# A change to a kernel

A Trainium2 kernel in Tile. Each change is traced through the code before it is run; then its result is given, and at the end why.

## The inputs

From the reference program:

~~~python
D_MODEL = 1024
BATCH = 1
SEQ = 256
DEPTH = 2
GRID_W = 64
CTX_LEN = 256
CHUNK = 64
N_MIXERS = 2
RET_HEADS = 4
RET_QK = D_MODEL
RET_V = 2 * D_MODEL
RET_DK = RET_QK // RET_HEADS
RET_DV = RET_V // RET_HEADS
RET_IN = 2 * RET_QK + 2 * RET_V
GLA_HEADS = 4
GLA_K = D_MODEL // 2
GLA_V = D_MODEL
GLA_DK = GLA_K // GLA_HEADS
GLA_DV = GLA_V // GLA_HEADS
GLA_GATE_RANK = 16
GLA_TAU = 16.0
GLA_IN = 2 * GLA_K + 2 * GLA_V + 2 * GLA_GATE_RANK
D_FF = ((8 * D_MODEL // 3 + 255) // 256) * 256
N_EXPERTS = 8
TOP_K = 2
D_FF_EXPERT = 7 * D_MODEL // 2
ROPE_BASE = 10000.0
EPS = 1e-6
N_RET = (DEPTH + 1) // 2
N_GLA = DEPTH // 2
kernel_name = 'hybrid_retention_gla_moe_prefix_dit'
_drawn_inputs = setup_inputs
def setup_inputs(seed: int = 0) -> dict:
    key = jax.random.key(seed)
    keys = iter(jax.random.split(key, 32))
    f32 = jnp.float32
    d = D_MODEL
    def nrm(shape, scale):
        return jax.random.normal(next(keys), shape, f32) * scale
    base_decay = jnp.log(-jnp.log1p(-(2.0 ** (-5.0 - jnp.arange(RET_HEADS, dtype=f32)))))
    return {
        'x': nrm((BATCH, SEQ, d), 1.0),
        'c': nrm((BATCH, d), 1.0),
        'ctx': nrm((BATCH, CTX_LEN, d), 1.0),
        'c_ctx': nrm((d,), 1.0),
        'ada_w': nrm((DEPTH, d, 6 * d), 0.5 * d ** -0.5),
        'ada_b': nrm((DEPTH, 6 * d), 0.02),
        'norm_mix_g': 1.0 + nrm((DEPTH, d), 0.02),
        'norm_ffn_g': 1.0 + nrm((DEPTH, d), 0.02),
        'final_g': 1.0 + nrm((d,), 0.02),
        'ret_w_in': nrm((N_RET, d, RET_IN), d ** -0.5),
        'ret_log_decay': base_decay[None, None, :] + nrm((N_RET, 2, RET_HEADS), 0.1),
        'ret_gn_w': 1.0 + nrm((N_RET, RET_V), 0.02),
        'ret_gn_b': nrm((N_RET, RET_V), 0.02),
        'ret_w_out': nrm((N_RET, RET_V, d), RET_V ** -0.5),
        'gla_w_in': nrm((N_GLA, d, GLA_IN), d ** -0.5),
        'gla_w_gate_up': nrm((N_GLA, 2, GLA_GATE_RANK, GLA_K), GLA_GATE_RANK ** -0.5),
        'gla_b_gate': nrm((N_GLA, 2, GLA_K), 0.1),
        'gla_norm_g': 1.0 + nrm((N_GLA, GLA_V), 0.02),
        'gla_w_out': nrm((N_GLA, GLA_V, d), GLA_V ** -0.5),
        'ffn_w_gate': nrm((N_RET, d, D_FF), d ** -0.5),
        'ffn_w_up': nrm((N_RET, d, D_FF), d ** -0.5),
        'ffn_w_down': nrm((N_RET, D_FF, d), D_FF ** -0.5),
        'moe_w_router': nrm((N_GLA, d, N_EXPERTS), d ** -0.5),
        'moe_w_gate': nrm((N_GLA, N_EXPERTS, d, D_FF_EXPERT), d ** -0.5),
        'moe_w_up': nrm((N_GLA, N_EXPERTS, d, D_FF_EXPERT), d ** -0.5),
        'moe_w_down': nrm((N_GLA, N_EXPERTS, D_FF_EXPERT, d), D_FF_EXPERT ** -0.5),
    }
def setup_inputs(seed=0):
    import zlib
    import numpy as np
    out = dict(_drawn_inputs(seed))
    spreads = {}
    factors = {'norm_mix_g': 3.826,
     'norm_ffn_g': 4.301,
     'final_g': 3.003,
     'ret_gn_w': 8.0,
     'ret_gn_b': 8.0,
     'gla_b_gate': 5.438,
     'gla_norm_g': 8.0}
    for name, (base, spread) in spreads.items():
        noise = np.random.default_rng([zlib.crc32(name.encode()), seed]).standard_normal(out[name].shape)
        drawn = base * np.exp(spread * noise) if base else spread * noise
        out[name] = jnp.asarray(drawn.astype(out[name].dtype))
    for name, factor in factors.items():
        out[name] = (out[name] * factor).astype(out[name].dtype)
    return out
~~~

## The kernel

This version passes the check below. Parts that the changes do not touch are left out, as marked.

~~~python
from contextlib import ExitStack
from itertools import chain, cycle
import concourse.bass as bass
import concourse.tile as tile
from concourse import mybir
from concourse._compat import with_exitstack
F32 = mybir.dt.float32
F32R = mybir.dt.float32r
AF = mybir.ActivationFunctionType
OP = mybir.AluOpType
P = 128
D = 1024
KT = D // P
# ... lines 14 to 16 left out
BUFS = {"raw": 4, "wlo": 3, "whi": 3}
STREAMS = ((0, slice(256, 512)), (1, slice(0, 256)))
@with_exitstack
def tile_hybrid(ctx: ExitStack, tc: tile.TileContext, a, out):
    nc = tc.nc
    cp = ctx.enter_context(tc.tile_pool(name="cp", bufs=1))
    wp = ctx.enter_context(tc.tile_pool(name="wp", bufs=3))
    state = {"pieces": 2}
    def held(ends=None):
        order = ExitStack()
        for ins in state.get("hold", ()) if ends is None else ends:
            order.enter_context(tc.issue_after(ins))
        return order
    def slot(kind, dt=F32R):
        where = next(state["plan"][kind]) if "plan" in state else "a"
# ... lines 32 to 36 left out
    def wraw(src, cuts=None):
        k = src.shape[1]
        v = slot("raw", F32)[:, :k * src.shape[2]].rearrange("p (k n) -> p k n", k=k)
        with held(state.get("queue", ())):
            for ns in cuts or (slice(0, src.shape[2]),):
                i = nc.sync.dma_start(v[:, :, ns], src[:, :, ns])
        if "queue" in state:
            state["queue"] = [i.ins]
        return v
    def wsplit(src, lo_engine=nc.vector, cuts=None):
        if state.get("ready"):
            return state["ready"].pop(0)
        raw = wraw(src, cuts)
        k, n = src.shape[1:]
        hi, lo = (slot(kind)[:, :k * n].rearrange("p (k n) -> p k n", k=k) for kind in ("whi", "wlo"))
        with held():
            step = k // state["pieces"]
            for ns in cuts or (slice(0, n),):
                for ks in (slice(i, i + step) for i in range(0, k, step)):
                    state["split"] = nc.scalar.copy(hi[:, ks, ns], raw[:, ks, ns])
                    state["lost"] = lo_engine.tensor_tensor(lo[:, ks, ns], raw[:, ks, ns], hi[:, ks, ns].bitcast(F32), OP.subtract)
        return hi, lo
    def rows(w, r0, nr, c0, ncol):
        return w[r0:r0 + nr, c0:c0 + ncol].rearrange("(k p) n -> p k n", p=P)
    def mm3(ps, lh, ll, rh, rl, first, last):
        nc.tensor.matmul(ps, lh, rh, start=first, stop=False)
        nc.tensor.matmul(ps, lh, rl, start=False, stop=False)
        nc.tensor.matmul(ps, ll, rh, start=False, stop=last)
    tp = ctx.enter_context(tc.tile_pool(name="tp", bufs=3))
    pro = ExitStack()
    pr = pro.enter_context(tc.tile_pool(name="pr", bufs=1, reuse_waits="tile"))
    tokens = [pr.tile([P, 2, D], F32, name=n) for n in ("tok_ctx", "tok_lat")]
    base = cp.tile([P, 257], F32, name="base")
    junk = pr.tile([P, D], F32, name="junk")
# ... lines 71 to 85 left out
    nc.scalar.dma_start(ld, a["ret_log_decay"][0].unsqueeze(0).to_broadcast([P, 2, 4]))
    ident = base[:, 0:128]
    fold = base[:, 128:256]
    one = cp.tile([P, 1], F32, name="one")
    nc.vector.memset(one, 1.0)
    ones = one.to_broadcast([P, P])
    inv = cp.tile([P, 1], F32, name="inv")
    nc.vector.memset(inv, 1.0 / D)
    epsc = cp.tile([P, 1], F32, name="epsc")
    nc.vector.memset(epsc, EPS)
    act = ExitStack()
    ap = act.enter_context(tc.tile_pool(name="ap", bufs=1, side="right", reuse_waits="tile"))
    xs = [ap.tile([P, KT, 256], F32, tag=f"x{i}", name=f"x{i}") for i in range(2)]
    hh = ap.tile([P, KT, NTOK], F32R, name="hh")
    hl = ap.tile([P, KT, NTOK], F32R, tag="hl", name="hl")
    vecT = cp.tile([P, 128], F32, name="vecT")
    wrt = cp.tile([P, KT, 8], F32, name="wrt")
    adabT = cp.tile([P, 96], F32, name="adabT")
    cT = cp.tile([P, KT, 32], F32, name="cT")
    nc.vector.memset(cT, 0.0)
# ... lines 106 to 117 stand in the diff
    def ada_cols(layer, c0, n):
        ada_flush()
        ps = new_ps("psada")
        raw = wraw(rows(a["ada_w"][layer], 0, D, c0, n))
        for k in range(KT):
            g = 32 * (k % 4)
            nc.tensor.matmul(ps[g:g + 32, :n], cT[:, k, :], raw[:, k, :], start=k < 4, stop=k >= 4)
        ada_end(layer, c0, n, ps)
    def ada_chunk(layer, c):
        ada_flush()
        ps = new_ps("psada")
        for hf in range(2):
            raw = (state.get("ada_raw") or [ada_raw(layer, c, hf)]).pop(0)
            for k in range(4):
                nc.tensor.matmul(ps[32 * k:32 * k + 32, :], cT[:, hf * 4 + k, :], raw[:, k, :],
                                 start=hf == 0, stop=hf == 1)
        ada_end(layer, c * 512, 512, ps)
    def ada_end(layer, c0, n, ps):
        part = tp.tile([P, NTOK], F32, tag="sq", bufs=2, name="part")[:, :n]
        nc.vector.transpose(part, ps[:, :n])
# ... lines 138 to 156 stand in the diff
            self.adder = nc.gpsimd
        def square(self, kt):
            if kt == 0:
                self.acc = tp.tile([P, 256], F32, tag="acc", name="acc", bufs=2)
            sq = self.acc if kt == 0 else tp.tile([P, 256], F32, tag="half", name="sq")
            self.squared = nc.scalar.activation(sq, xs[self.s][:, kt, :], AF.Square).ins
            if kt == KT - 1:
                self.sq = sq
            elif kt:
                self.adder.tensor_tensor(self.acc, self.acc, sq, OP.add)
        def stat(self):
            self.root(self.mean(), 1.0)
        def mean(self):
            ps = new_ps("psms")
            for i in range(2):
                for t in (self.acc, self.sq):
                    self.meant = nc.tensor.matmul(ps[:, i:i + 1], t[:, i * 128:i * 128 + 128], inv,
                                                  start=t is self.acc, stop=t is self.sq).ins
            return ps[:, 0:2]
        def root(self, mean, scale):
            w = tp.tile([P, 8], F32, tag="rs", name="rs", bufs=2)
            m, t, r, u = (w[:, 2 * i:2 * i + 2] for i in range(4))
            nc.vector.tensor_scalar(m, mean, scale, EPS, OP.mult, OP.add)
# ... lines 180 to 183 left out
            nc.vector.tensor_scalar(u, u, -0.5, 1.5, OP.mult, OP.add)
            nc.vector.tensor_tensor(r, r, u, OP.mult)
            dg = tp.tile([P, 256], F32, tag="half", name="dg")
# ... lines 187 to 190 left out
        def spread(self):
            ps = new_ps("psr")[:, 0:256]
            nc.tensor.matmul(ps, ones, self.dg, start=True, stop=True)
            self.r = tp.tile([P, 256], F32, tag="rstd", name="rstd", bufs=2)
            nc.scalar.copy(self.r, ps)
        def apply(self, *kts):
            s, sl = self.s, self.sl
            A = self.A() if callable(self.A) else self.A
            for kt in kts:
                tmp = tp.tile([P, 256], F32, tag="half", name="tmp")
                B = mods[self.layer][:, self.which * 24 + kt, s:s + 1]
                nc.vector.scalar_tensor_tensor(tmp, xs[s][:, kt, :], A[:, kt, s:s + 1], self.r, OP.mult, OP.mult)
                nc.scalar.activation(hh[:, kt, sl], tmp, AF.Identity, bias=B)
                nc.vector.scalar_tensor_tensor(hl[:, kt, sl], tmp, B, hh[:, kt, sl].bitcast(F32), OP.add, OP.subtract)
# ... lines 205 to 210 left out
    class Boundary:
        def __init__(self, layer, which, base_col, order):
            A = []
            def get():
                if not A:
                    A.append(gain(layer, which, base_col))
                return A[0]
            self.order = order
            self.first, self.second = (Norm(layer, which, get, st) for st in order)
# ... lines 220 to 240 left out
    def add_gated(mt, ps, layer, which, streams, off=0):
        for s, sl in streams:
            g = mods[layer][:, which * 24 + 16 + mt, s:s + 1]
            i = nc.vector.scalar_tensor_tensor(xs[s][:, mt, :], ps[:, sl.start - off:sl.stop - off], g, xs[s][:, mt, :],
                                               OP.mult, OP.add)
            state["added"] = i.ins
    with ExitStack() as ph:
        p0 = ExitStack()
        state["pp"] = p0.enter_context(tc.tile_pool(name="pp", bufs=8, space=bass.MemoryType.PSUM))
        state["banks"] = 8
        ps = new_ps("psv")
        nc.tensor.transpose(ps[:, :16], vec[0:16, :], ident[:16, :16])
        for s in range(2):
            nc.scalar.activation(cT[:, :, s], ps[:, 8 * s:8 * s + 8], AF.Silu)
        norms = []
        for st, t in zip(STREAMS[::-1], tokens):
            ss = tp.tile([P, 2], F32, tag="ss", name="ss", bufs=2)
# ... lines 258 to 260 left out
            norms[-1].root(ss, 1.0 / D)
# ... lines 262 to 269 left out
        def vectors():
            ps = new_ps("psv2")
            nc.tensor.transpose(ps[:, 128:224], adab, ident[:96, :96])
            nc.scalar.copy(adabT, ps[:, 128:224])
            nc.tensor.transpose(ps[:, 0:128], vec, ident)
            nc.scalar.copy(vecT, ps[:, 0:128])
        A = cp.tile([P, KT, 2], F32, name="A00")
        for n in norms:
            n.A = A
        def modulate(q):
            ada_flush()
            gain(0, 0, 16, A, slice(2 * q, 2 * q + 2))
# ... lines 282 to 291 left out
        retention(tc, nc, a, locals(), new_ps, wsplit, wraw, rows, mm3, add_gated, ada_chunk)
        edge2 = Boundary(1, 0, 24, STREAMS)
        ffn(tc, nc, a, locals(), new_ps, wsplit, rows, mm3, add_gated)
        tail = gla(tc, nc, a, locals(), new_ps, wsplit, rows, mm3, add_gated)
        moe(tc, nc, a, out, locals(), new_ps, wsplit, rows, mm3)
        act.close()
def run(steps):
    for _ in steps:
        pass
def weave(a, b, na, nb):
    i = j = 0
    a_on = b_on = True
    while a_on or b_on:
        if a_on and (not b_on or i * nb <= j * na):
            i += 1
            a_on = next(a, StopIteration) is not StopIteration
        else:
            j += 1
            b_on = next(b, StopIteration) is not StopIteration
def retention(tc, nc, a, env, new_ps, wsplit, wraw, rows, mm3, add_gated, ada_chunk):
    hh, hl, vecT, ident, cp, tp, epsc = (env[k] for k in ("hh", "hl", "vecT", "ident", "cp", "tp", "epsc"))
    w_in = a["ret_w_in"][0]
    w_out = a["ret_w_out"][0]
    with ExitStack() as ph:
# ... lines 316 to 318 left out
        def mask(h):
            tab = wraw(a["k_ret"])
            dm = rp.tile([P, 384], F32, tag="dm", name="dm")
            cm = rp.tile([P, 384], F32, tag="cm", name="cm")
            e = [tp.tile([P, NTOK], F32, tag="sq", bufs=2, name=f"e{i}")[:, :384] for i in range(2)]
# ... lines 324 to 328 left out
            nc.gpsimd.tensor_tensor(dm, e[0], e[1], OP.add)
            e = [tp.tile([P, NTOK], F32, tag="sq", bufs=2, name=f"x{i}")[:, :384] for i in range(2)]
# ... lines 331 to 334 left out
            nc.gpsimd.tensor_tensor(cm, e[0], e[1], OP.add)
# ... lines 336 to 340 left out
            nc.vector.tensor_sub(lo, src, hi.bitcast(F32))
        def pair(shape, tag):
            return [rp.tile([P] + shape, F32R, tag=tag + n, name=tag + n) for n in "hl"]
        def qk_proj(h):
            res = []
            for which, c0 in (("q", h * 256), ("k", 3072 + h * 256)):
                wh, wl = wsplit(rows(w_in, 0, D, c0, 256))
                th, tl = pair([2, NTOK], which)
                for dt in range(2):
                    ps = new_ps()
# ... lines 351 to 356 stand in the diff
                    src = ps[:, 256:512].rearrange("p (r c) -> p r c", r=4)
                    cos, sin = (rope[:, i, 0:4].unsqueeze(2) if dt == 0 else rope[:, i, 4:68].unsqueeze(1) for i in range(2))
                    cos, sin = (x.to_broadcast([P, 4, 64]) for x in (cos, sin))
                    nc.scalar.copy(sw[0:64], src[64:128])
                    nc.scalar.copy(sw[64:128], src[0:64])
                    nc.vector.tensor_tensor(t, src, cos, OP.mult)
                    nc.vector.tensor_tensor(sw, sw, sin, OP.mult)
                    nc.vector.tensor_tensor(t, t, sw, OP.add)
                    split(t, *(x[:, dt, 256:512].rearrange("p (r c) -> p r c", r=4) for x in (th, tl)))
                res.append((th, tl))
            return res
        def scores(q, k, dm, cm):
            pc, pl = pair([2, NTOK], "pc"), pair([2, 256], "pl")
            for jt in range(2):
                js = slice(jt * 128, jt * 128 + 128)
                m0 = 128 - 128 * jt
                for own, dst, ks, qs in ((cm, pc, js, slice(0, 512)),
                                         (None, pl, slice(256 + jt * 128, 384 + jt * 128), slice(256, 512))):
                    ps = new_ps()[:, 0:qs.stop - qs.start]
                    for dt in range(2):
                        mm3(ps, k[0][:, dt, ks], k[1][:, dt, ks], q[0][:, dt, qs], q[1][:, dt, qs], dt == 0, dt == 1)
                    t = tp.tile([P, NTOK], F32, tag="sq", bufs=2, name="t")[:, 0:qs.stop - qs.start]
                    nc.vector.tensor_tensor(t[:, 0:256], ps[:, 0:256], dm[:, m0:m0 + 256], OP.mult)
                    if own is not None:
                        nc.vector.tensor_tensor(t[:, 256:512], ps[:, 256:512], own[:, m0:m0 + 256], OP.mult)
                    split(t, dst[0][:, jt, :], dst[1][:, jt, :])
            return pc, pl
        def v_steps(h, v, n=2):
            pss = [new_ps() for _ in range(4)]
            step = KT // n
            for kt in range(KT):
                k = kt % step
                if k == 0:
                    wh, wl = wsplit(rows(w_in, kt * 128, step * 128, 4096 + h * 512, 512))
# ... lines 391 to 396 stand in the diff
        def new_v():
            return pair([4, 512], "v")
        def v_proj(h):
            v = new_v()
            for _ in v_steps(h, v):
                pass
            return v
        def pv(pc, pl, v):
            o = [rp.tile([P, 4, 256], F32, tag="o", name="o", bufs=2) for _ in range(2)]
            for tt in range(4):
# ... lines 407 to 410 left out
                for n, (ph, plo, j) in enumerate(src):
# ... lines 412 to 421 left out
                nc.vector.scalar_tensor_tensor(u, var, EPS, r, OP.add, OP.mult)
                nc.vector.tensor_tensor(u, u, r, OP.mult)
                nc.vector.tensor_scalar(u, u, -0.5, 1.5, OP.mult, OP.add)
                nc.vector.tensor_tensor(r, r, u, OP.mult)
                for n in range(2):
                    nc.vector.tensor_scalar(o[n][:, tt, :], ps[:, n * 256:n * 256 + 256], mv[:, 0:1], r,
                                            OP.subtract, OP.mult)
            return o
        def g_proj(h):
            g = [rp.tile([P, NTOK], F32, tag="g", name="g", bufs=4) for _ in range(4)]
            for hf in range(2):
                wh, wl = wsplit(rows(w_in, 0, D, 1024 + h * 512 + hf * 256, 256))
                for m in range(2):
                    ps = new_ps()
# ... lines 436 to 441 stand in the diff
            oh, ol = [], []
            for ft in range(4):
                ps = new_ps()
                fs = slice(ft % 2 * 128, ft % 2 * 128 + 128)
                for tt in range(4):
                    nc.tensor.transpose(ps[:, tt * 128:tt * 128 + 128], o[ft // 2][:, tt, fs], ident)
                u = tp.tile([P, NTOK], F32, tag="sq", bufs=2, name="u")
                i = h * 4 + ft
                nc.scalar.activation(u, ps, AF.Identity, bias=vecT[:, 64 + i:65 + i], scale=vecT[:, 48 + i:49 + i])
# ... lines 451 to 458 left out
        def out_proj(h, oh, ol):
            ws = [wsplit(rows(w_out, h * 512, 512, nh * 512, 512)) for nh in range(2)]
            parts = [STREAMS] if h < 3 else [STREAMS[1:], STREAMS[:1]]
            for n, part in enumerate(parts):
                cols = slice(min(sl.start for _, sl in part), max(sl.stop for _, sl in part))
                for mt in range(KT):
                    ps = new_ps()
                    ms = slice(mt % 4 * 128, mt % 4 * 128 + 128)
                    wh, wl = ws[mt // 4]
# ... lines 468 to 473 stand in the diff
        v = new_v()
        steps = v_steps(0, v, 4)
        for q in range(4):
            env["modulate"](q)
            next(steps)
            next(steps)
            if q < 3:
                env["ada_cols"](0, 256 * q + 256, 256)
                env["ada_cols"](0, 1280 + 256 * q, 256)
        for _ in steps:
            pass
        nc.sync.dma_start(rope, a["k_rope"])
        lg = rp.tile([P, 2, 4], F32, name="lg")
        nc.scalar.activation(lg, ld, AF.Exp)
        nc.vector.tensor_scalar(lg, lg, -1.0, None, OP.mult)
        lg256 = rp.tile([P, 2, 4], F32, name="lg256")
        nc.vector.tensor_scalar(lg256, lg, 256.0, None, OP.mult)
# ... lines 491 to 516 stand in the diff
    hh, hl, tp = (env[k] for k in ("hh", "hl", "tp"))
    wg, wu, wd = (a["ffn_w_" + n][0] for n in ("gate", "up", "down"))
    with ExitStack() as ph:
        fp = ph.enter_context(tc.tile_pool(name="fp", bufs=2, reuse_waits="tile"))
        nc.sync.dma_start(env["wrt"], a["moe_w_router"][0].rearrange("(k p) e -> p k e", p=P))
        def up(c):
            ws = [wsplit(rows(w, 0, D, c * 256, 256)) for w in (wg, wu)]
            ah = fp.tile([P, 2, NTOK], F32R, tag="ah", name="ah")
            al = fp.tile([P, 2, NTOK], F32R, tag="al", name="al")
            banks = [[new_ps(), new_ps()] for _ in range(2)]
            for part, cols in enumerate([slice(0, 256), slice(256, 512)] if c == 0 else [slice(0, 512)]):
                ts = [tp.tile([P, NTOK], F32, tag="sq", bufs=2, name="t")[:, cols] for _ in range(2)]
                for n, (wh, wl) in enumerate(ws):
                    for m in range(2):
                        ms = slice(m * 128, m * 128 + 128)
                        ps, t = banks[n][m][:, cols], ts[m]
# ... lines 533 to 538 stand in the diff
                            nc.scalar.activation(t, ps, AF.Silu)
                        else:
                            nc.vector.tensor_tensor(t, t, ps, OP.mult)
                            nc.scalar.copy(ah[:, m, cols], t)
                            nc.vector.tensor_sub(al[:, m, cols], t, ah[:, m, cols].bitcast(F32))
            return ah, al
        def down(cs, acts):
            ws = [wsplit(rows(wd, c * 256, 256, 0, D)) for c in cs]
            last = len(cs) > 1
            for n, part in enumerate([[st] for st in env["edge2"].order] if last else [STREAMS]):
                cols = slice(min(sl.start for _, sl in part), max(sl.stop for _, sl in part))
                for mt in range(KT):
                    ps = new_ps()
                    ms = slice(mt * 128, mt * 128 + 128)
                    k = 2 * len(cs)
                    for ft in range(k):
                        wh, wl = ws[ft // 2]
# ... lines 556 to 561 stand in the diff
        prev = None
        n = DFF // 256
        for c in range(n):
# ... lines 565 to 574 stand in the diff
    hh, hl, tp, vecT, ident, epsc = (env[k] for k in ("hh", "hl", "tp", "vecT", "ident", "epsc"))
    w_in, w_out = a["gla_w_in"][0], a["gla_w_out"][0]
    lat = slice(256, 512)
    H = 4
    with ExitStack() as ph:
        gp = ph.enter_context(tc.tile_pool(name="gp", bufs=1, reuse_waits="tile"))
        masks = gp.tile([P, 7, 128], mybir.dt.uint8, name="masks")
        q, kl, kc = (gp.tile([P, H, 256], F32, name=n) for n in ("q", "kl", "kc"))
        L = gp.tile([P, 2, H, 514], F32, name="L")
        b, c, sf, pb = L[:, 0, :, 257:513], L[:, 1, :, 257:513], L[:, 0, :, 1:257], L[:, 1, :, 0:256]
# ... lines 585 to 589 left out
        slot = env["slot"]("raw", F32)
# ... lines 591 to 595 left out
        for d in range(2):
            for g in (0, 32, 64):
                nc.gpsimd.dma_start(wup[g + 16 * d:g + 16 * d + 16, d, :], a["gla_w_gate_up"][0, d])
            nc.gpsimd.dma_start(wup[96:98, d, :], a["gla_b_gate"][0, d:d + 1, :].to_broadcast([2, 512]))
        def gates(cols, at):
            zs = []
            for d in range(2):
                own = L[:, d, :, at[d]:at[d] + 256]
                for p in range(2):
# ... lines 605 to 608 left out
                    zs.append((own[:, 2 * p:2 * p + 2], ps.rearrange("p (h n) -> p h n", h=2)))
                    nc.scalar.activation(*zs[-1], AF.Abs)
            for f, k in ((AF.Exp, dict(scale=-1.0)), (AF.Ln, dict(bias=1.0))):
                for d in range(2):
                    own = L[:, d, :, at[d]:at[d] + 256]
                    nc.scalar.activation(own, own, f, **k)
            for own, z in zs:
                nc.vector.scalar_tensor_tensor(own, z, 0.0, own, OP.min, OP.subtract)
        def k_proj(ws, dst, cols, after=None):
            for p, (wh, wl) in enumerate(ws):
                ps = new_ps()
                for m in range(2):
# ... lines 621 to 626 left out
                    yield
                nc.scalar.copy(dst[:, 2 * p:2 * p + 2, :].rearrange("p h t -> p (h t)"), ps)
        def q_proj(p):
            wh, wl = wsplit(rows(w_in, 0, D, p * 256, 256))
            ps = new_ps()
            for m in range(2):
# ... lines 633 to 636 left out
                yield
# ... lines 638 to 642 left out
        def scan(t, back):
            t = t[:, ::-1] if back else t
            nc.vector.tensor_tensor_scan(t, one, t, 0.0, OP.mult, OP.add)
# ... lines 646 to 649 left out
        def cumulate_context():
            for d, t in enumerate((sf, pb)):
# ... lines 652 to 654 left out
                yield
        def scores(p, res):
# ... lines 657 to 668 left out
            for lv, s in enumerate((128, 64, 32, 16, 8, 4, 2, 1)):
# ... lines 670 to 675 left out
                bm = B[:, :, :, 0, s - 1:s].to_broadcast([P, 2, n, s])
                cm = C[:, :, :, 1, 0:1].to_broadcast([P, 2, n, s])
# ... lines 678 to 683 left out
                yield
# ... lines 685 to 693 left out
                else:
                    nc.vector.copy_predicated(pd.rearrange("p h j t -> p (h j) t"),
                                              masks[:, lv - 1, :].unsqueeze(1).to_broadcast([P, 4, 128]),
# ... lines 697 to 699 left out
            if p == 0:
                yield from cumulate_context()
            yield
# ... lines 703 to 711 left out
        def v_proj(p, res):
# ... lines 713 to 716 left out
            pss = [new_ps() for _ in range(4)]
            for hf in range(2):
                wh, wl = wsplit(rows(w_in, hf * 512, 512, 2048 + p * 512, 512))
                for k in range(4):
# ... lines 721 to 724 left out
                    yield
            for tt in range(4):
                nc.scalar.copy(v[:, tt, :], pss[tt])
        def r_proj(p, res):
            r = rr[:, 4 * p:4 * p + 4, :]
            res.append(r)
            for hf in range(2):
                wh, wl = wsplit(rows(w_in, 0, D, 512 + p * 512 + hf * 256, 256))
                ps = new_ps()
                for m in range(2):
# ... lines 735 to 738 left out
                    yield
                nc.scalar.copy(r[:, 2 * hf:2 * hf + 2, :], ps.rearrange("p (m t) -> p m t", m=2))
        def pv(p, pd, po, pc, v):
            os = [t[:, 2 * p:2 * p + 2, :] for t in (q, kl)]
            ss = gc.tile([P, 4], F32, tag="ss", name="ss", bufs=2)
            for it in range(2):
                ps = new_ps()
                ts = slice(it * 128, it * 128 + 128)
                for h in range(2):
                    src = [(pc[:, h, jt, ts], jt) for jt in range(2)]
                    src += [((pd if jt == it else po)[:, h, jt, :], 2 + jt) for jt in range(2)]
                    for n, (l, j) in enumerate(src):
                        nc.tensor.matmul(ps[:, h * 256:h * 256 + 256], l, v[:, j, h * 256:h * 256 + 256],
                                         start=n == 0, stop=n == 3)
                for h in range(2):
                    nc.scalar.copy(os[it][:, h, :], ps[:, h * 256:h * 256 + 256])
                    sq = tp.tile([P, 256], F32, tag="half", name="sq")
# ... lines 756 to 758 left out
        def normed(os, ss):
# ... lines 760 to 762 left out
            nc.vector.tensor_scalar(ss, ss, 1.0 / 256.0, EPS, OP.mult, OP.add)
# ... lines 764 to 768 left out
            nc.vector.tensor_scalar(u, u, -0.5, 1.5, OP.mult, OP.add)
            nc.vector.tensor_tensor(r, r, u, OP.mult)
            for it in range(2):
                nc.vector.tensor_tensor(os[it], os[it], r[:, 2 * it:2 * it + 2].unsqueeze(2).to_broadcast([P, 2, 256]), OP.mult)
            return os
        def gated(p, o, r):
# ... lines 775 to 777 left out
            for h in range(2):
                ps = new_ps()
                u = tp.tile([P, NTOK], F32, tag="sq", bufs=2, name="u")
                for m in range(2):
# ... lines 782 to 786 left out
                    nc.vector.scalar_tensor_tensor(u[:, m * 256:m * 256 + 256], ps[:, m * 256:m * 256 + 256],
                                                   vecT[:, i:i + 1], r[:, ft, :], OP.mult, OP.mult)
# ... lines 789 to 792 left out
        def out_weights(p):
            return [wsplit(rows(w_out, p * 512, 512, nh * 512, 512)) for nh in range(2)]
        def out_proj(ws, oh, ol, then=None):
            if then:
                then(-1)
            for mt in range(KT):
# ... lines 799 to 806 left out
                yield
        wk = [wsplit(rows(w_in, 0, D, 1536 + p * 256, 256)) for p in range(2)]
        run(k_proj(wk, kl, lat, env["edge2"].after))
        wa = env["wraw"](rows(w_in, 0, D, 3072, 32))
        wh = gp.tile([P, 2048], F32R, tag="v", name="wa")
        wh, wl = (wh[:, i:i + 768].rearrange("p (k c n) -> p k c n", k=KT, c=3) for i in (0, 768))
        wa = wa.unsqueeze(2).to_broadcast([P, KT, 3, 32])
# ... lines 814 to 818 left out
        state = env["state"]
        state["hold"] = env["edge2"].second.ends
        with env["held"]():
            nc.scalar.copy(wuh, wup)
            nc.vector.scalar_tensor_tensor(wuh[64:98], wuh[64:98].bitcast(F32), env["base"][64:98, 256:257], wup[64:98],
                                           OP.mult, OP.add)
# ... lines 825 to 841 left out
        def context_gates():
            gates(slice(0, 256), (0, 1))
            yield
        weave(chain(q_proj(1), context_gates(), v_proj(0, v), r_proj(0, r)), scores(0, s0), 15, 11)
        level = scores(1, s1)
        next(level)
# ... lines 848 to 857 left out
        state["plan"] = {"raw": iter(state["spare"]), "wlo": cycle("a"), "whi": cycle("a")}
        state["ada_raw"] = [env["ada_raw"](1, 10, hf) for hf in range(2)]
        env["ada_chunk"](1, 10)
# ... lines 861 to 864 left out
def moe(tc, nc, a, out, env, new_ps, wsplit, rows, mm3):
    hh, ap, tp, ident, mods = (env[k] for k in ("hh", "ap", "tp", "ident", "mods"))
    xT = env["xs"][0]
    wrt = env["wrt"]
    E, FE, FC = 8, 3584, 512
# ... lines 870 to 874 left out
    with ExitStack() as ph:
        mp = ph.enter_context(tc.tile_pool(name="mp", bufs=1, reuse_waits="tile"))
        xp = ph.enter_context(tc.tile_pool(name="xp", bufs=2))
        env["state"]["more"] = mp
        km = mp.tile([P, 320], F32, name="km")
        xl = mp.tile([P, 2, D], F32, name="xl")
        g2b = mp.tile([P, D], F32, name="g2b")
        state = env["state"]
        nc.gpsimd.dma_start(km, a["k_moe"])
        upper, iota, tri = km[:, 0:128], km[:, 128:256], km[:, 256:320].rearrange("p (e f) -> p e f", e=E)
        one = env["ones"]
# ... lines 886 to 892 stand in the diff
        def rstd(mean, scale=1.0):
            m, t, r, u = (w3[:, i, :] for i in range(4))
            nc.vector.tensor_scalar(m, mean, scale, EPS, OP.mult, OP.add)
            nc.scalar.activation(t, m, AF.Sqrt)
            nc.vector.reciprocal(r, t)
            nc.vector.tensor_tensor(u, m, r, OP.mult)
            nc.vector.tensor_tensor(u, u, r, OP.mult)
            nc.vector.tensor_scalar(u, u, -0.5, 1.5, OP.mult, OP.add)
            nc.vector.tensor_tensor(r, r, u, OP.mult)
            return r
        def spread_row(col, dst):
            ps = new_ps()
            for k in range(4):
                nc.tensor.matmul(ps[:, k * 128:k * 128 + 128], col(k).to_broadcast([P, P]), ident, start=True, stop=True)
            nc.scalar.copy(dst, ps if len(dst.shape) == 2 else ps.rearrange("p (a n) -> p a n", a=dst.shape[1]))
        us = [new_ps() for _ in range(2)]
# ... lines 909 to 913 left out
        th = mp.tile([P, 2, D], F32R, name="th")
        turned = []
        norm = env["Norm"](1, 1, A, STREAMS[0])
        norm.adder = nc.vector
        def turn_tokens(q):
            for tt in range(2):
# ... lines 920 to 922 left out
                turned.append(ps)
            return i.ins
        def keep_tokens(q):
            for tt, ps in enumerate(turned[2 * q:2 * q + 2]):
                (nc.scalar.copy if q else nc.vector.tensor_copy)(xl[:, tt, q * 512:q * 512 + 512], ps)
        cb = mp.tile([P, E], F32, name="cb")
        def then(mt):
            if mt < 0:
# ... lines 931 to 933 left out
                state["plan"]["raw"] = chain(["b", "b", "a", "a", "a"], 2 * start, cycle("abbbaaa"))
                state["ada_raw"] = [env["ada_raw"](1, 11, hf) for hf in range(2)]
                env["ada_chunk"](1, 11)
                ps = new_ps()
                for kt in range(KT):
                    nc.tensor.matmul(ps[:, 0:E], mods[1][:, 24 + kt, 0:1].to_broadcast([P, P]), wrt[:, kt, :],
                                     start=kt == 0, stop=kt == KT - 1)
                nc.scalar.copy(cb, ps[:, 0:E])
                ready.append(wsplit(rows(sel(wg, 0), 0, 512, 0, FC)))
            else:
                if mt == 0:
                    env["ada_flush"]()
                norm.square(mt)
            if mt == 5:
                turn_tokens(0)
                ready.append(wsplit(rows(sel(wg, 0), 512, 512, 0, FC), nc.gpsimd))
# ... lines 950 to 953 left out
        with env["held"]([norm.squared]):
            ready.append(wsplit(rows(sel(wu, 0), 0, 512, 0, FC), nc.gpsimd))
# ... lines 956 to 966 left out
        lg = mp.tile([P, 2, E], F32, name="lg")
        for tt in range(2):
            nc.vector.scalar_tensor_tensor(lg[:, tt, :], us[tt][:, 0:E], r[:, tt:tt + 1], cb, OP.mult, OP.add)
        tl = mp.tile([P, 2, D], F32R, name="tl")
        def normed(q):
            qs = slice(512 * q, 512 * q + 512)
            for tt in range(2):
                rt = r[:, tt:tt + 1]
                i = nc.scalar.activation(th[:, tt, qs], xl[:, tt, qs], AF.Copy, scale=rt)
                state["hold"] = [i.ins, nc.vector.scalar_tensor_tensor(tl[:, tt, qs], xl[:, tt, qs], rt,
                                                                       th[:, tt, qs].bitcast(F32), OP.mult, OP.subtract).ins]
        gt = mp.tile([P, 2, E, E], F32, name="gt")
        eq = mp.tile([P, 2, E, E], F32, name="eq")
        selm = mp.tile([P, 2, E], F32R, name="selm")
        left = mp.tile([P, 2, E], F32, name="left")
        gate = mp.tile([P, 2, E], F32, name="gate")
        mx = mp.tile([P, 2], F32, name="mx")
        other = lg.unsqueeze(2).to_broadcast([P, 2, E, E])
        mine = lg.unsqueeze(3).to_broadcast([P, 2, E, E])
        nc.vector.tensor_tensor(gt, other, mine, OP.is_gt)
        nc.vector.tensor_tensor(eq, other, mine, OP.is_equal)
        nc.vector.tensor_tensor(eq, eq, tri.unsqueeze(1).to_broadcast([P, 2, E, E]), OP.mult)
        nc.vector.tensor_tensor(gt, gt, eq, OP.add)
        nc.vector.tensor_reduce(left, gt, mybir.AxisListType.X, OP.add)
        chosen = nc.vector.tensor_scalar(selm, left, 1.5, None, OP.is_lt)
        nc.vector.tensor_scalar(left, left, 1.5, None, OP.is_gt)
# ... lines 993 to 995 left out
        pos = mp.tile([P, 2, E], F32, name="pos")
        ps = new_ps()
# ... lines 998 to 1000 left out
        nc.vector.scalar_tensor_tensor(pos, left, 4096.0, ps[:, 0:16].rearrange("p (t e) -> p t e", t=2), OP.mult, OP.add)
        cmax = mp.tile([1, 1], F32, name="cmax")
        cint = mp.tile([1, 1], mybir.dt.int32, name="cint")
# ... lines 1004 to 1006 left out
        def late_work():
# ... lines 1008 to 1010 left out
            nc.vector.tensor_reduce(cmax, ps[0:1, 0:8], mybir.AxisListType.X, OP.max)
            nc.vector.tensor_copy(cint, cmax)
            nc.vector.tensor_reduce(mx, lg, mybir.AxisListType.X, OP.max)
            nc.vector.tensor_tensor(gate, lg, mx.unsqueeze(2).to_broadcast([P, 2, E]), OP.subtract)
            nc.scalar.activation(gate, gate, AF.Exp)
            nc.vector.tensor_tensor(gate, gate, selm.bitcast(F32), OP.mult)
            nc.vector.tensor_reduce(mx, gate, mybir.AxisListType.X, OP.add)
            nc.vector.reciprocal(mx, mx)
            nc.vector.tensor_tensor(gate, gate, mx.unsqueeze(2).to_broadcast([P, 2, E]), OP.mult)
            for hf in range(2):
                spread_row(lambda k: mods[1][:, 40 + 4 * hf + k, 0:1], g2b[:, hf * 512:hf * 512 + 512])
        env["p0"].close()
        env["state"]["pp"] = ph.enter_context(tc.tile_pool(name="pm", bufs=8, space=bass.MemoryType.PSUM, reuse_waits="tile"))
# ... lines 1024 to 1026 left out
        def gather(p_col, g_col, n):
            w = n * 128
            odd = state["pair"] = 1 - state.get("pair", 0)
# ... lines 1030 to 1032 left out
            GT = GG[:, 4 * odd + 2:4 * odd + 2 + n, :].rearrange("p e (t s) -> p e t s", t=2)
# ... lines 1034 to 1039 left out
            def turned():
# ... lines 1041 to 1052 left out
            def piece(kt):
                ps = new_ps()[:, 0:w]
                ks = slice(kt * 128, kt * 128 + 128)
                for n, (src, tt) in enumerate(((th, 0), (th, 1), (tl, 0), (tl, 1))):
                    nc.tensor.matmul(ps, src[:, tt, ks], G[:, tt].rearrange("p e s -> p (e s)"), start=n == 0, stop=n == 3)
                t = tp.tile([P, 256], F32, tag="half", name="t")[:, 0:w]
                x, xlo = (v[:, kt].rearrange("p e s -> p (e s)") for v in (xh, xw))
                At, Bt = A[:, kt, 0:1], mods[1][:, 24 + kt, 0:1]
                nc.scalar.activation(x, ps, AF.Identity, bias=Bt, scale=At)
                nc.vector.tensor_scalar(t, ps, At, Bt, OP.mult, OP.add)
                nc.gpsimd.tensor_tensor(xlo, t, x.bitcast(F32), OP.subtract)
            pieces = [onehot] + [lambda kt=kt: piece(kt) for kt in range(KT)] + [turned]
# ... lines 1065 to 1067 left out
        def up(e, c, xh, xw, mid=()):
            pss = [new_ps(), new_ps()]
            t = tp.tile([P, NTOK], F32, tag="sq", bufs=2, name="t")
# ... lines 1071 to 1073 left out
            for w, ps in zip((wg, wu), pss):
                for hf in range(2):
                    wh, wl = wsplit(rows(sel(w, e), hf * 512, 512, c * FC, FC))
# ... lines 1077 to 1097 left out
        def down(e, c, ah, al, y, last=False, mid=None, between=None):
            for hf in range(2):
                cuts = [slice(0, 512), slice(512, 1024)] if last and hf else None
                wh, wl = wsplit(rows(sel(wd, e), c * FC + hf * 256, 256, 0, D), cuts=cuts)
# ... lines 1102 to 1109 left out
        def gated(y, gs, nh):
            t = tp.tile([P, NTOK], F32, tag="sq", bufs=2, name="t")
# ... lines 1112 to 1121 left out
        def scatter(GT, ys, tt, nh):
# ... lines 1123 to 1129 left out
            nc.vector.tensor_tensor(xl[:, tt, ns], xl[:, tt, ns], ps, OP.add)
        def new_y():
            return [new_ps("y", 2, "y") for _ in range(2)]
# ... lines 1133 to 1153 left out
        for n, (e, c) in enumerate(items):
            if n >= len(items) - 2:
                state["pieces"] = 2
            if e and e % 2 == 0 and c == 0:
                while todo:
# ... lines 1159 to 1165 left out
            else:
# ... lines 1167 to 1169 left out
                for _ in range(-(-len(todo) // max(1, NC - c)) if e or c > 3 else 0):
# ... lines 1171 to 1180 left out
        fg = [tp.tile([P, 256], F32, tag=tag, name="fg", bufs=2) for tag in ("acc", "rstd") for _ in range(2)]
        for i, t in enumerate(fg):
            nc.scalar.dma_start(t, a["final_g"][i * 256:i * 256 + 256].unsqueeze(0).to_broadcast([P, 256]))
        ss = mp.tile([P, 2, 2], F32, name="ss")
# ... lines 1185 to 1191 left out
        def finish(xf, o):
            nc.vector.tensor_tensor(ss[:, 0, :], ss[:, 0, :], ss[:, 1, :], OP.add)
            r = rstd(ss[:, 0, :], 1.0 / D)
            for tt in range(2):
                nc.vector.tensor_scalar(o[:, tt, 0:512], xf[:, tt, 0:512], r[:, tt:tt + 1], None, OP.mult)
                nc.scalar.activation(o[:, tt, 512:1024], xf[:, tt, 512:1024], AF.Copy, scale=r[:, tt:tt + 1])
                nc.sync.dma_start(out[0, tt * 128:tt * 128 + 128, :], o[:, tt, :])
        def pair():
            return [env["slot"]("raw", F32).rearrange("p (t n) -> p t n", t=2) for _ in range(2)]
# ... lines 1201 to 1206 left out
        _, _, gs, GT = ex[E - 1]
# ... lines 1208 to 1212 left out
        finish(xf, o)
# ... lines 1214 to 1217 left out
        with tc.If(many > 128):
            nc.vector.tensor_scalar(pos, pos, -128.0, None, OP.add)
            with tc.For_i(0, E, 1) as e:
# ... lines 1221 to 1232 left out
                for t in (pos, gate):
                    r = mp.tile([P, 2, E], F32, tag="rot", name="rot")
# ... lines 1235 to 1240 left out
            finish(xf, o)
_INS = ['x', 'c', 'ctx', 'c_ctx', 'ada_w', 'ada_b', 'norm_mix_g', 'norm_ffn_g', 'final_g',
# ... lines 1243 to 1246 left out
def constants():
# ... lines 1248 to 1274 left out
    for n, w in enumerate((64, 32, 16, 8, 4, 2, 1)):
        lvl[:, n] = (j // (2 * w) == i // (2 * w)) & (j // w != i // w)
    return {"k_moe": km, "k_lvl": lvl.reshape(P, 896), "k_base": base, "k_rope": rope, "k_ret": tab}
def kernel(**inputs):
# ... lines 1279 to 1283 left out
    for name, v in {**{n: inputs[n] for n in _INS}, **constants()}.items():
        v = np.ascontiguousarray(v)
        arrays[f"in_{name}_dram"] = v
        args[name] = nc.dram_tensor(f"in_{name}_dram", v.shape, mybir.dt.from_np(v.dtype), kind="ExternalInput").ap()
# ... lines 1288 to 1292 left out
~~~

## The check

Each version is built for the chip and then run in the instruction-level simulator with its race detector on. The run must end, and the outputs must be finite and agree with the reference within bounds. A version can fail by a data race, a semaphore race, a deadlock, NaN or inf, wrong values, a read of memory that it has not written, or a refusal by the build. The simulator fills memory that was never written with NaN and refuses most reads of bytes that still belong to an earlier tile. Tile gives a tile its slot at its first write; tiles of one tag take their slots in the order in which the code first writes them, while other ready work may be reordered; a deadlock over slots is found when the kernel is built.

## Change 1, to the kernel above

~~~diff
--- before.py
+++ after.py
@@ -106,12 +106,12 @@
     mods = [cp.tile([P, 48, 2], F32, name=f"mod{i}") for i in range(2)]
     def new_ps(name="ps", bufs=None, tag="ps"):
         return state["pp"].tile([P, 512], F32, tag=tag, name=name, bufs=bufs or state["banks"])
-    def gain(layer, which, base_col, A=None, ks=slice(0, KT)):
+    def gain(layer, which, base_col, A=None, ks=slice(0, KT), streams=2):
         A = A or cp.tile([P, KT, 2], F32, name=f"A{layer}{which}")
         n = ks.stop - ks.start
-        g = vecT[:, base_col + ks.start:base_col + ks.stop].unsqueeze(2).to_broadcast([P, n, 2])
-        sc = mods[layer][:, which * 24 + 8 + ks.start:which * 24 + 8 + ks.stop, :]
-        nc.vector.scalar_tensor_tensor(A[:, ks, :], sc, 1.0, g, OP.add, OP.mult)
+        g = vecT[:, base_col + ks.start:base_col + ks.stop].unsqueeze(2).to_broadcast([P, n, streams])
+        sc = mods[layer][:, which * 24 + 8 + ks.start:which * 24 + 8 + ks.stop, :streams]
+        nc.vector.scalar_tensor_tensor(A[:, ks, :streams], sc, 1.0, g, OP.add, OP.mult)
         return A
     def ada_raw(layer, c, hf):
         return wraw(rows(a["ada_w"][layer], hf * 512, 512, c * 512, 512))
@@ -138,19 +138,64 @@
         k = n // 32
         rows2 = tp.tile([P, 16, 2], F32, tag="rows2", name="rows2", bufs=1)[:, :k, :]
         nc.vector.tensor_copy(rows2, part.rearrange("p (j r) -> p j r", r=32)[:, :, 0:2])
-        def finish():
-            ps2 = new_ps("psada2")[:, :2 * k]
-            nc.tensor.matmul(ps2, fold, rows2.rearrange("p j s -> p (j s)"), start=True, stop=True)
-            r, k4 = c0 // 128, n // 128
-            own = ps2.rearrange("p (m q s) -> p m q s", q=4, s=2)
-            for q in range(4):
-                qs = slice(32 * q, 32 * q + 32)
-                b = adabT[qs, layer * 48 + r:layer * 48 + r + k4].unsqueeze(2).to_broadcast([32, k4, 2])
-                nc.vector.tensor_tensor(mods[layer][qs, r:r + k4, :], own[qs, :, q, :], b, OP.add)
-        state["ada"] = finish
+        state["ada"] = lambda: ada_fold(layer, c0, rows2)
+    def ada_fold(layer, c0, rows2, streams=2):
+        k = rows2.shape[1]
+        ps = new_ps("psada2")[:, :2 * k].rearrange("p (j s) -> p j s", s=2)[:, :, :streams]
+        nc.tensor.matmul(ps, fold, rows2[:, :, :streams], start=True, stop=True)
+        r, k4 = c0 // 128, k // 4
+        own = ps.rearrange("p (m q) s -> p m q s", q=4)
+        for q in range(4):
+            qs = slice(32 * q, 32 * q + 32)
+            b = adabT[qs, layer * 48 + r:layer * 48 + r + k4].unsqueeze(2).to_broadcast([32, k4, streams])
+            nc.vector.tensor_tensor(mods[layer][qs, r:r + k4, :streams], own[qs, :, q, :], b, OP.add)
     def ada_flush():
         if state.get("ada"):
             state.pop("ada")()
+    def ada_units(units):
+        def load(layer, c0, streams):
+            return wraw(rows(a["ada_w"][layer], 0, D, c0, 256))
+        raw = load(*units[0])
+        yield 5
+        for n, (layer, c0, streams) in enumerate(units):
+            sums = [tp.tile([P, 256], F32, tag="acc", name="sum", bufs=2) for _ in range(streams)]
+            for k in range(KT):
+                for s, t in enumerate(sums):
+                    w = cT[:, k, s:s + 1]
+                    if k == 0:
+                        nc.vector.tensor_scalar(t, raw[:, k, :], w, None, OP.mult)
+                    else:
+                        nc.vector.scalar_tensor_tensor(t, raw[:, k, :], w, t, OP.mult, OP.add)
+                if k % 4 == 4 - 1 and k < KT - 1:
+                    yield 2.5
+            if n < len(units) - 1:
+                raw = load(*units[n + 1])
+            yield 2.5
+            if n % 2 == 0:
+                rows2 = tp.tile([P, 16, 2], F32, tag="rows2", name="rows2", bufs=1)
+            for s, t in enumerate(sums):
+                b = tp.tile([P, 256], F32, tag="half", name="turned")
+                nc.vector.transpose(b, t)
+                nc.vector.tensor_reduce(rows2[:, n % 2 * 8:n % 2 * 8 + 8, s], b.rearrange("p (j r) -> p j r", r=32),
+                                        mybir.AxisListType.X, OP.add)
+            if n % 2:
+                yield 8
+                ada_fold(layer, c0 - 256, rows2, streams)
+            state["left"] -= 1
+            yield 3
+    def ada_plan(layer, chunks, both):
+        units = [(layer, c * 512 + i, 2 if c < both else 1) for c in chunks for i in (0, 256)]
+        state["left"] = len(units)
+        state["steps"] = ada_units(units)
+        state["due"] = next(state["steps"])
+    def ada_beat(time):
+        if state.get("left"):
+            state["due"] -= time
+            while state["left"] and state["due"] <= 0:
+                state["due"] += next(state["steps"])
+    def ada_until(left):
+        while state["left"] > left:
+            state["due"] = next(state["steps"])
     class Norm:
         def __init__(self, layer, which, A, stream):
             self.layer, self.which, self.A, (self.s, self.sl) = layer, which, A, stream
@@ -351,6 +396,7 @@
                     ms = slice(dt * 128, dt * 128 + 128)
                     for kt in range(KT):
                         mm3(ps, wh[:, kt, ms], wl[:, kt, ms], hh[:, kt, :], hl[:, kt, :], kt == 0, kt == KT - 1)
+                    env["ada_beat"](5.12)
                     split(ps[:, 0:256], th[:, dt, 0:256], tl[:, dt, 0:256])
                     t = tp.tile([P, NTOK], F32, tag="sq", bufs=2, name="t")
                     t, sw = (t[:, i:i + 256].rearrange("p (r c) -> p r c", r=4) for i in (0, 256))
@@ -391,6 +437,7 @@
                 for tt in range(4):
                     ts = slice(tt * 128, tt * 128 + 128)
                     mm3(pss[tt], hh[:, kt, ts], hl[:, kt, ts], wh[:, k, :], wl[:, k, :], kt == 0, kt == KT - 1)
+                env["ada_beat"](2.56)
                 yield
             for tt in range(4):
                 split(pss[tt], v[0][:, tt, :], v[1][:, tt, :])
@@ -436,6 +483,7 @@
                     ms = slice(m * 128, m * 128 + 128)
                     for kt in range(KT):
                         mm3(ps, wh[:, kt, ms], wl[:, kt, ms], hh[:, kt, :], hl[:, kt, :], kt == 0, kt == KT - 1)
+                    env["ada_beat"](5.12)
                     nc.scalar.activation(g[hf * 2 + m], ps, AF.Silu)
             return g
         def gated(h, o, g):
@@ -468,6 +516,7 @@
                     for ft in range(4):
                         mm3(ps[:, cols], wh[:, ft, ms], wl[:, ft, ms], oh[ft][:, cols],
                             ol[ft][:, cols.start // 128:cols.stop // 128, :], ft == 0, ft == 3)
+                    env["ada_beat"](2.56)
                     add_gated(mt, ps, 0, 0, part)
                     if h == 3:
                         env["edge"].before(n, mt)
@@ -491,26 +540,24 @@
         dm, cm = mask(0)
         qT, kT = qk_proj(0)
         pc, pl = scores(qT, kT, dm, cm)
-        ada_chunk(0, 4)
+        env["ada_plan"](0, (4, 5, 6, 7, 8, 9, 10, 11), 12)
         for h in range(4):
             if h < 3:
                 g = g_proj(h)
                 o = pv(pc, pl, v)
-                ada_chunk(0, (5, 9, 7)[h])
                 dm, cm = mask(h + 1)
                 qT, kT = qk_proj(h + 1)
                 oh, ol = gated(h, o, g)
                 v = v_proj(h + 1)
-                ada_chunk(0, (8, 6, 10)[h])
                 pc, pl = scores(qT, kT, dm, cm)
-                env["ada_flush"]()
+                if h == 0:
+                    env["ada_until"](12)
                 out_proj(h, oh, ol)
             else:
                 o = pv(pc, pl, v)
                 g = g_proj(h)
-                ada_chunk(0, 11)
                 oh, ol = gated(h, o, g)
-                env["ada_flush"]()
+                env["ada_until"](0)
                 out_proj(h, oh, ol)
 def ffn(tc, nc, a, env, new_ps, wsplit, rows, mm3, add_gated):
     ada_chunk = env["ada_chunk"]
@@ -533,6 +580,7 @@
                         for kt in range(KT):
                             mm3(ps, wh[:, kt, ms], wl[:, kt, ms], hh[:, kt, cols], hl[:, kt, cols],
                                 kt == 0, kt == KT - 1)
+                        env["ada_beat"](5.12)
                         if c == 0 and part == 0:
                             env["edge"].after(2 * n + m)
                         if n == 0:
@@ -556,6 +604,7 @@
                         ah, al = acts[ft // 2]
                         mm3(ps[:, cols], wh[:, ft % 2, ms], wl[:, ft % 2, ms], ah[:, ft % 2, cols], al[:, ft % 2, cols],
                             ft == 0, ft == k - 1)
+                    env["ada_beat"](1.28)
                     add_gated(mt, ps, 0, 1, part)
                     if last:
                         env["edge2"].before(n, mt)
@@ -565,10 +614,10 @@
             cur = up(c)
             if prev is not None and c < n - 1:
                 down([c - 1], [prev])
-            if c < 10:
-                ada_chunk(1, c)
+            if c == 0:
+                env["ada_plan"](1, range(10), 4)
             if c == n - 1:
-                env["ada_flush"]()
+                env["ada_until"](0)
                 down([c - 1, c], [prev, cur])
             prev = cur
 def gla(tc, nc, a, env, new_ps, wsplit, rows, mm3, add_gated):
@@ -886,7 +935,7 @@
         up01, one01 = (mp.tile([P, P], F32R, name=n) for n in ("up01", "one01"))
         nc.gpsimd.tensor_copy(up01, upper)
         nc.gpsimd.tensor_copy(one01, one)
-        A = env["gain"](1, 1, 40, mp.tile([P, KT, 2], F32, name="A11"))
+        A = env["gain"](1, 1, 40, mp.tile([P, KT, 2], F32, name="A11"), streams=1)
         aw = mp.tile([P, KT, E], F32, name="aw")
         nc.vector.tensor_tensor(aw, wrt, A[:, :, 0:1].to_broadcast([P, KT, E]), OP.mult)
         w3 = mp.tile([P, 4, 2], F32, name="w3")
~~~

### Trace

1. Hunks in order.
   - `gain` gets `streams`, which narrows three operands on their last axis.
   - `finish` becomes `ada_fold(layer, c0, rows2, streams)`: one PSUM tile of tag `ps`, `fold`, and slices of `mods`.
   - New `ada_units`, `ada_plan`, `ada_beat`, `ada_until`: a generator using the raw slot, tags `acc` (2), `half` (3), `rows2` (1), and VectorE.
   - `env["ada_beat"]` calls go into `qk_proj`, `v_steps`, `g_proj`, `out_proj`, `up` and `down`.
   - The `ada_chunk` calls of `retention` and `ffn` become `ada_plan` and `ada_until`.
   - `moe` calls `gain` with `streams=1`.

2. Names. `retention` and `ffn` receive `locals()` of `tile_hybrid`, where the new functions are defined before the calls. Beats in `v_steps(0, v, 4)` and `qk_proj(0)` come before `ada_plan`. There `state.get("left")` is None, so they do nothing.

3. Pending old work. Is one closure lost? The last `ada_cols` runs at q=2, and `modulate(3)` starts with `ada_flush()`. Nothing is pending when `ada_plan` begins. The lambda closes over the call's own `rows2`, `c0` and `layer`, so it cannot see later values.

4. Arithmetic of the new path. For `raw` [128, 8, 256], `sums[s][p, col]` is the sum over k of `raw[p,k,col] * cT[p,k,s]`. The 32x32 block transpose gives `b[p, 32j+r] = t[32g+r, 32j + p%32]`, where g is p's group. Reducing over r leaves the group's partial sum for column 32j + p%32 in `rows2[p, j, s]`. The old path placed the same kind of partial there: four partition groups, each holding a partial sum for that column, then `fold`. The old groups split the contraction by k and the new ones by partition, but `fold` adds the four groups in both cases. The meaning fits.

5. Indices. Unit n=0 (chunk 4, c0=2048) creates `rows2` and fills j 0:8. Unit n=1 (c0=2304) fills 8:16 and calls `ada_fold(0, 2304-256=2048, ...)`. There k=16, k4=4, r=16, and `mods[0][qs, 16:20]` is written. Middle, n=8 and 9 (chunk 8): r=32:36. Last, n=15 (chunk 11, c0=5888): base 5632, r=44:48, within 48. For `ada_cols`, `rows2` has 8 rows, so k4=2, as before. `own` splits j into (m, q) with q=4, the old order.

6. One-stream shapes. With `streams=1` the fold matmul reads `rows2[:, :, :1]`, [128,16,1] with step 2. It writes a PSUM view of the same shape, within one bank and with `start=True, stop=True`. Column 1 of `rows2` is never written; is it read? The matmul slice excludes it, and `b` broadcasts to [32, k4, 1]. For layer 1, chunks 4 to 9 leave `mods[1][:, 16:40, 1]` unwritten.

7. Readers of that unwritten part. The gain of `edge2` (layer 1, which 0) reads columns 8:16 for both streams, and `B` reads 0:8. These are chunks 0 to 3, which get two streams because `c < 4`. The `moe` gain reads 32:40 with `:1` and writes `A[..., :1]`. `aw`, `gather` and the bias terms read `0:1`, and `Norm(1, 1, A, STREAMS[0])` has s=0. `spread_row` reads `40+...` at 0:1. The gate 16:24 is read in `out_proj` of `gla`, whose lines are left out. Every printed GLA operand there is 256 latent tokens wide and `xT` is `xs[0]`, so stream 0 is the only stream to gate. No printed line reads the gap.

8. Completion before use. `out_proj(0)` reads gate columns 16:24 in `add_gated`, so chunks 4 and 5 must be folded by then. `left` starts at 16 and is decremented after each unit, for odd units after the fold. `ada_until(12)` stops once units 0 to 3 are done, so both folds are traced first. At h=3 `ada_until(0)` precedes `out_proj`, hence the edge norm and the FFN. In `ffn`, `ada_until(0)` precedes the last `down`, where `edge2.before` starts.

9. Generator end. The last unit decrements `left` to 0 and then yields 3. Both loops test `left` before another `next`, so StopIteration is not reached. The closing unit is odd in both plans (16 and 20 units), so no half chunk is stranded.

10. Slot cycle on `acc`. Two sums take both slots; can a Norm want one between? Norm squares occur at the edges: the h=3 `out_proj` comes after `ada_until(0)`, and `edge.after` runs in `up(0)`, before the second plan. The next unit's sums wait for the previous pair's transposes, which are traced earlier. `rows2` (1 slot): the even unit's tile follows the preceding fold in trace order.

11. Slot cycle on `raw` (4). `raw` of unit n+1 is loaded before unit n's transposes and consumed after waits of at most 2.5+8+3, then 2.5 for its second half. That is about 16 units of beat time. In `ffn` an `up` takes 2 raws over 4*5.12 and a `down` 1 raw over 8*1.28, so about 3 other raws fall between. In retention, a load at the last `g_proj` beat is followed by `mask`'s raw, q's and k's: 3. A load at the end of `v_proj` is followed by 2 raws of `out_proj`, then 20 units of beats.
    Should a fifth come, would it close a ring? The consumers need only `raw`, `cT`, `acc` and the prior transposes on VectorE. They do not need the later fold or its PSUM tile, so they can go ahead as ready work. No ring is visible.

12. PSUM. A fold inside `v_steps` comes after all four `pss` are opened; with 8 banks there is room. In `up`, four banks plus a fold or two fit. Each fold has its own tile, so it does not clear another group's bits: the Trainium skill's PSUM page gives a starting matmul the whole bank, over the quadrants it writes, as its zero region.

13. Legality. `tensor_scalar(t, raw, w, None, OP.mult)` takes a [128,1] fp32 pointer, and the `scalar_tensor_tensor` inputs all start at partition 0, so the quadrant condition on the Trainium skill's VectorE page does not arise. `tensor_reduce` writes fp32 [128,8] with step 2 into SBUF along X, the free axis that page allows. The fold adds read `own[qs]` from PSUM and `adabT[qs]` from SBUF, one PSUM input. In-place accumulation on `t` uses equal patterns. No new tag or size is added, so space is unchanged.

14. Weighing. No fault is met. The riskiest new access is the set of `mods[1]` columns left unwritten for stream 1; it is closed by `2 if c < both else 1` with `both=4`, together with the `0:1` readers. The unseen lines of `gla`'s `out_proj` and the raw slot order leave some doubt. The forecast is that the version ends with matching outputs.

Verdict before the run: it passes the check (chance of passing: 84 in 100).

### Result

The version passed the check.

## Why change 1 passed

A near version read memory that it had not written, or went out of bounds:

~~~text
RuntimeError: Attempt to read data for sbuf tensor mod1_105 (id: 24) accessed memory that's partially uninitialized
~~~

From that version to this one:

~~~diff
--- before.py
+++ after.py
@@ -107,10 +107,10 @@
     def new_ps(name="ps", bufs=None, tag="ps"):
         return state["pp"].tile([P, 512], F32, tag=tag, name=name, bufs=bufs or state["banks"])
-    def gain(layer, which, base_col, A=None, ks=slice(0, KT)):
+    def gain(layer, which, base_col, A=None, ks=slice(0, KT), streams=2):
         A = A or cp.tile([P, KT, 2], F32, name=f"A{layer}{which}")
         n = ks.stop - ks.start
-        g = vecT[:, base_col + ks.start:base_col + ks.stop].unsqueeze(2).to_broadcast([P, n, 2])
-        sc = mods[layer][:, which * 24 + 8 + ks.start:which * 24 + 8 + ks.stop, :]
-        nc.vector.scalar_tensor_tensor(A[:, ks, :], sc, 1.0, g, OP.add, OP.mult)
+        g = vecT[:, base_col + ks.start:base_col + ks.stop].unsqueeze(2).to_broadcast([P, n, streams])
+        sc = mods[layer][:, which * 24 + 8 + ks.start:which * 24 + 8 + ks.stop, :streams]
+        nc.vector.scalar_tensor_tensor(A[:, ks, :streams], sc, 1.0, g, OP.add, OP.mult)
         return A
     def ada_raw(layer, c, hf):
@@ -936,5 +936,5 @@
         nc.gpsimd.tensor_copy(up01, upper)
         nc.gpsimd.tensor_copy(one01, one)
-        A = env["gain"](1, 1, 40, mp.tile([P, KT, 2], F32, name="A11"))
+        A = env["gain"](1, 1, 40, mp.tile([P, KT, 2], F32, name="A11"), streams=1)
         aw = mp.tile([P, KT, E], F32, name="aw")
         nc.vector.tensor_tensor(aw, wrt, A[:, :, 0:1].to_broadcast([P, KT, E]), OP.mult)
~~~

The place nearest to breaking is stream 1 of `mods[1]`. With `2 if c < both else 1` and `both` = 4, chunks 4 to 9 of layer 1 are folded with `streams=1`. The add then writes only `mods[layer][qs, r:r + k4, :streams]`, so columns 16 to 39 of `mods[1]` get stream 0 alone.

The MoE gain, `which` = 1, takes `sc` from columns 32 to 39. In the near version `sc` ends in `:`, so it takes both streams, and `scalar_tensor_tensor` reads bytes that nobody wrote. The message says so: `mod1_105`, "partially uninitialized". It names the tensor and not the instruction, but the only lines that differ are those of `gain` and its MoE call.

Here `streams=1` narrows `sc`, `g` and the output to `:streams`. That leaves `A[..., 1]` of `A11` unwritten in turn; the printed readers take `A[:, :, 0:1]` and `A[:, kt, 0:1]`, and `norm` uses stream 0 of `STREAMS[0]`. The gain for `edge2` keeps both streams, over columns 8 to 15, which chunks 2 and 3 write in full.

The rule, that a version can fail by a read of memory that it has not written, comes from the message and the check. In the kernel before the change the fold wrote `mods[layer][qs, r:r + k4, :]`, both streams.

On a chip. No chip run of this version is shown, and a pass in the simulator leaves that open.

The trace in hindsight. Step 7 decided it: it set the unwritten columns against their readers and found the `moe` gain reading "32:40 with `:1`", the line the near version lacks.

Step 11's count, "an `up` takes 2 raws over 4*5.12", holds for c > 0, where it matters: at c == 0 there are two parts, so eight beats, but they come before `ada_plan(1, ...)`, with `left` at 0, and do nothing. Its no-ring finding rests on reordering of ready work and is partly a guess; the pass settles that the build found no cycle.

Step 10 rests partly on left-out Norm and edge lines. Step 7 left the gate reads of `gla`'s `out_proj` open; the pass shows that no unwritten byte is read there.

To carry over. When a change stops computing part of a tile, list every reader of that tile, including helpers shared by several callers, and check that each reads only the slice still written.
